# A change to a kernel

A Trainium2 kernel in raw Bass. Each change is traced through the code before it is run; then its result is given, and at the end why.

## The inputs

From the reference program:

~~~python
D_MODEL = 1024
BATCH = 1
SEQ = 512
DEPTH = 2
DEC_BATCH = 8
DEC_SEQ = 4
PAST_LEN = 4096
PAGE_SIZE = 128
N_A_LAYERS = DEPTH // 2
N_B_LAYERS = DEPTH - N_A_LAYERS
CONV_WIDTH = 31
D_FF = 4 * D_MODEL
N_HEADS = 8
QK_NOPE_DIM = 128
QK_ROPE_DIM = 64
V_HEAD_DIM = 128
Q_LORA = 768
KV_LORA = 256
ROPE_BASE = 10000.0
Q_BLOCK = 128
RMS_EPS = 1e-6
LN_EPS = 1e-5
ATTN_SCALE = (QK_NOPE_DIM + QK_ROPE_DIM) ** -0.5
kernel_name = 'yoco_conformer_conv_mla_decoder_step'
_drawn_inputs = setup_inputs
def setup_inputs(seed: int = 0) -> dict:
    key = jax.random.key(seed)
    ks = iter(jax.random.split(key, 40))
    f32 = jnp.float32
    n_pages = PAST_LEN // PAGE_SIZE
    n_used = DEC_BATCH * n_pages
    n_phys = (n_used * 5) // 4
    def nrm(shape, scale):
        return jax.random.normal(next(ks), shape, f32) * scale
    def gain(shape):
        return 1.0 + nrm(shape, 0.05)
    na, nbl = N_A_LAYERS, N_B_LAYERS
    d = D_MODEL
    page_table = jax.random.permutation(next(ks), n_phys)[:n_used].reshape(DEC_BATCH, n_pages).astype(jnp.int32)
    return {
        'x_prompt': nrm((BATCH, SEQ, d), 1.0),
        'x_sample': nrm((DEC_BATCH, DEC_SEQ, d), 1.0),
        'state_conv': nrm((na, DEC_BATCH, CONV_WIDTH - 1, d), 0.5),
        'cache_ckv': nrm((n_phys, PAGE_SIZE, KV_LORA), 1.0),
        'cache_kpe': nrm((n_phys, PAGE_SIZE, QK_ROPE_DIM), 1.0),
        'page_table': page_table,
        'g_mix': gain((DEPTH, d)),
        'g_ffn': gain((DEPTH, d)),
        'w_up': nrm((DEPTH, d, D_FF), d ** -0.5),
        'w_down': nrm((DEPTH, D_FF, d), 0.5 * D_FF ** -0.5),
        'w_pw1': nrm((na, d, 2 * d), d ** -0.5),
        'b_pw1': nrm((na, 2 * d), 0.02),
        'w_dw': nrm((na, CONV_WIDTH, d), CONV_WIDTH ** -0.5),
        'b_dw': nrm((na, d), 0.02),
        'g_cln': gain((na, d)),
        'b_cln': nrm((na, d), 0.02),
        'w_pw2': nrm((na, d, d), d ** -0.5),
        'b_pw2': nrm((na, d), 0.02),
        'g_kv_in': gain((d,)),
        'w_dkv': nrm((d, KV_LORA), d ** -0.5),
        'g_ckv': gain((KV_LORA,)),
        'w_kr': nrm((d, QK_ROPE_DIM), d ** -0.5),
        'w_uk': nrm((KV_LORA, N_HEADS, QK_NOPE_DIM), KV_LORA ** -0.5),
        'w_uv': nrm((KV_LORA, N_HEADS, V_HEAD_DIM), KV_LORA ** -0.5),
        'w_dq': nrm((nbl, d, Q_LORA), d ** -0.5),
        'g_q': gain((nbl, Q_LORA)),
        'w_uq': nrm((nbl, Q_LORA, N_HEADS * QK_NOPE_DIM), Q_LORA ** -0.5),
        'w_qr': nrm((nbl, Q_LORA, N_HEADS * QK_ROPE_DIM), Q_LORA ** -0.5),
        'w_o': nrm((nbl, N_HEADS * V_HEAD_DIM, d), (N_HEADS * V_HEAD_DIM) ** -0.5),
        'g_final': gain((d,)),
    }
def setup_inputs(seed=0):
    import zlib
    import numpy as np
    out = dict(_drawn_inputs(seed))
    spreads = {}
    factors = {'cache_ckv': 2.77,
     'cache_kpe': 5.254,
     'b_pw1': 2.716,
     'b_cln': 4.382,
     'b_pw2': 2.711,
     'g_q': 8.0}
    for name, (base, spread) in spreads.items():
        noise = np.random.default_rng([zlib.crc32(name.encode()), seed]).standard_normal(out[name].shape)
        drawn = base * np.exp(spread * noise) if base else spread * noise
        out[name] = __import__('jax').numpy.asarray(drawn.astype(out[name].dtype))
    for name, factor in factors.items():
        out[name] = (out[name] * factor).astype(out[name].dtype)
    return out
~~~

## The kernel

This version passes the check below. Parts that the changes do not touch are left out, as marked.

~~~python
from contextlib import ExitStack
import concourse.bass as bass
import numpy as np
from concourse import mybir
F32 = mybir.dt.float32
F32R = mybir.dt.float32r
I32 = mybir.dt.int32
ALU = mybir.AluOpType
ACT = mybir.ActivationFunctionType
AX = mybir.AxisListType
P = 128
D = 1024
DC = D // P
NP = 512
NB, NT = 8, 4
NS = NB * NT
T = NP + NS
HALF = T // 2
FF = 4096
# ... lines 20 to 26 stand in the diff
QL, KL = 768, 256
QC, KC = QL // P, KL // P
PAST, PAGE = 4096, 128
PAGES = PAST // PAGE
RPC = 8
CK = P * RPC
CPS = PAST // CK
NCH = NB * CPS
CB = 6
SETS = 4
SK = CK // 2
NSC = NCH // 2
SPB = CPS // 2
SMP_GAP = (DC * T - RPC * KL - RPC * ROPE - SK - SETS * P - 2 * P - 2 * NS - SETS * NS - 2 * SPB * NS
           - 2 * SETS - SETS - 4 - 2 - 2 * (SETS + 1) * SPB - 3 - 4 * (SETS + 1) * SPB)
SCALE = float((P + ROPE) ** -0.5)
BIG = 3.0e38
RMS_EPS, LN_EPS = 1e-6, 1e-5
ROPE_BASE = 10000.0
# ... lines 46 to 57 stand in the diff
class Seq:
    def __init__(self, eng, sem, lag=0, n=0):
        self.eng, self.sem, self.n, self.lag, self.term = eng, sem, n - lag, 0, None
    def __call__(self, k=1):
        self.n += k
        if self.term is not None:
            self.eng.wait_ge(self.sem, self.term + self.n)
        elif self.n > 0:
            self.eng.wait_ge(self.sem, self.n)
# ... lines 67 to 124 left out
def decoder_program(nc, xT, hist, vecs, cons, rope_tab, rows0, page_table, cache_ckv, cache_kpe, w_pw1, w_pw2, w_up, w_down,
# ... lines 126 to 132 left out
    U_PW2, U_KV, U_KR, U_DQ = at_u["pw2", 0, 0], at_u["dkv", 0, 0], at_u["kr", 0, 0], at_u["dq", 0, 0]
    U_WO = at_u["wo", 0, 0]
    ML = [U_PW2 + DC, U_WO + DC]
    MB = [units[m].block for m in ML]
    PER = 2 * DC
    LASTF = [m + (FB - 1) * PER for m in ML]
    with ExitStack() as ctx:
        def sb(name, shape, dt=F32, to=ctx):
            return to.enter_context(nc.sbuf_tensor(name, shape, dt))
        def sem(name):
            return ctx.enter_context(nc.semaphore(name))
        x = sb("x", [P, DC, T])
        mh, ml = sb("mh", [P, DC, T], F32R), sb("ml", [P, DC, T], F32R)
        raw = sb("raw", [P, 2, DC * 2 * P])
        wh, wl = sb("wh", [P, 2, D], F32R), sb("wl", [P, 2, D], F32R)
        t0, t1 = sb("t0", [P, T]), sb("t1", [P, T])
        sq = sb("sq", [P, 2, T])
        acc = sb("acc", [P, T])
        rstd = sb("rstd", [P, T])
        vec, con = sb("vec", [P, NVEC]), sb("con", [P, NCON])
        qs = sb("qs", [P, KC + 2, NB, NS])
        eps = sb("eps", [P, 3])
        v_new = sb("v_new", [NS, KL])
        k_new = sb("k_new", [P, 3, NS])
        rows = sb("rows", [P, NB, CPS], I32)
        pt, r0 = sb("pt", [P, NB], I32), sb("r0", [P, CPS], I32)
        wuv = sb("wuv", [P, KC, NH, P])
        ps = ctx.enter_context(nc.psum_tensor("ps", [P, 8, 512], F32))
        first_half = ExitStack()
        xh, xl = sb("xh", [P, DC, T], F32R, first_half), sb("xl", [P, DC, T], F32R, first_half)
        conv_mem = ExitStack()
# ... lines 164 to 170 stand in the diff
        wuk = sb("wuk", [P, NH, KL], F32, att_mem)
        kh, kl = sb("kh", [P, 3, T], F32R, att_mem), sb("kl", [P, 3, T], F32R, att_mem)
        vh, vl = sb("vh", [P, 4, KL], F32R, att_mem), sb("vl", [P, 4, KL], F32R, att_mem)
        qh, ql = sb("qh", [P, KC, NP], F32R, att_mem), sb("ql", [P, KC, NP], F32R, att_mem)
        pr = sb("pr", [P, 10 * P], F32, att_mem)
        rope = sb("rope", [P, 2, T], F32, att_mem)
# ... lines 177 to 211 left out
        s_vec, s_con, s_hist, s_idx, s_att = (sem(n) for n in ("s_vec", "s_con", "s_hist", "s_idx", "s_att"))
        s_x = [sem(f"s_x{i}") for i in range(4)]
        w_in = [sem("w_in0"), sem("w_in1")]
        w_hi, w_lo = sem("w_hi"), sem("w_lo")
        mm, freed = sem("mm"), sem("freed")
        src, hi, lo = sem("src"), sem("hi"), sem("lo")
        sq_src, sq_out, sq_used = sem("sq_src"), sem("sq_out"), sem("sq_used")
        sum_mm, root, recip = sem("sum_mm"), sem("root"), sem("recip")
        setup = sem("setup")
        dve_at, act_at, pool_at = sem("dve_at"), sem("act_at"), sem("pool_at")
# ... lines 222 to 229 stand in the diff
        vt_mm, vt_hi, vt_lo = sem("vt_mm"), sem("vt_hi"), sem("vt_lo")
        q_hi = sem("q_hi")
        sc_mm, sc_max, pr_exp, pr_out = sem("sc_mm"), sem("sc_max"), sem("pr_exp"), sem("pr_out")
        pt_mm, pt_hi, pt_lo = sem("pt_mm"), sem("pt_hi"), sem("pt_lo")
        pv_mm, pv_hi, pv_lo = sem("pv_mm"), sem("pv_hi"), sem("pv_lo")
        uv_hi = sem("uv_hi")
        c_in = [sem(f"c_in{i}") for i in range(CB)]
        kt_mm, kt_act, kt_dve = sem("kt_mm"), sem("kt_act"), sem("kt_dve")
        ks_mm, ks_max, ks_exp = sem("ks_mm"), sem("ks_max"), sem("ks_exp")
        kp_mm, kp_out = sem("kp_mm"), sem("kp_out")
        ko_mm, ko_out = sem("ko_mm"), sem("ko_out")
        n_mm, n_max, n_exp, n_pt, n_out = (sem(n) for n in ("n_mm", "n_max", "n_exp", "n_pt", "n_out"))
        zeros = sem("zeros")
        e_in, e_diff, e_exp, e_wn, e_fold, e_mm, e_out = (
            sem(n) for n in ("e_in", "e_diff", "e_exp", "e_wn", "e_fold", "e_mm", "e_out"))
        s_mm, s_hi, s_lo = sem("s_mm"), sem("s_hi"), sem("s_lo")
        y_out, y_out2, s_out = sem("y_out"), sem("y_out2"), sem("s_out")
# ... lines 247 to 253 stand in the diff
            return con[:, CON["mask"] + 384 - P * i:CON["mask"] + 512]
        def latents(j):
            return (nat0, nat1)[j % CB][:, :] if j % CB < 2 else nat[:, j % CB - 2, :]
        def rotaries(j):
            return (kp0, kp1)[j % CB][:, :] if j % CB < 2 else kp[:, j % CB - 2, :]
        mask_new = con[:, CON["maskn"]:CON["maskn"] + 2 * NS].rearrange("p (a b) -> p a b", a=2)
        def halves(ap):
            return ap.rearrange("p (a b) -> p a b", a=2)
        def acc_of(u):
            return ps[:, 2 * (u % 2):2 * (u % 2) + 2, 0:HALF]
        def f32(ap):
# ... lines 265 to 271 stand in the diff
            return ps[:, 3 + (b + 1) % 2, 0:KC * NS]
        POFF = [0, P, 3 * P, 6 * P]
        TOFF = [0, 4 * P, 7 * P, 9 * P]
        TW = [4 * P, 3 * P, 2 * P, P]
        def weight(w, u):
            un = units[u]
            return w[:, u % 2, 0:un.nk * un.m].rearrange("p (c m) -> p c m", c=un.nk)
# ... lines 279 to 292 left out
        def _(sp):
# ... lines 294 to 296 left out
            def load(n, split=None, f=None):
                b, name, i = blocks[n], blocks[n]["name"], blocks[n]["n"]
                if split is not None:
                    sp.wait_ge(w_lo, split)
                if name == "pw1":
                    parts = [(j * P, w_pw1[:, j * D + i * P:j * D + (i + 1) * P]) for j in range(2)]
                elif name == "kr":
                    parts = [(j * ROPE, w_kr) for j in range(2)]
                elif name[:2] == "up":
                    parts = [(0, w_up[int(name[2])][:, bass.ds(f * D + i[1] * P, 2 * P)])]
                elif name[:4] == "down":
                    parts = [(0, w_down[int(name[4])][bass.ds(f * D, D), i[1] * P:(i[1] + 2) * P])]
                elif name == "dkv":
                    parts = [(0, w_dkv)]
                else:
                    w = dict(pw2=w_pw2, dq=w_dq, uq=w_uq, qr=w_qr, wo=w_o)[name]
                    parts = [(0, w[:, i * P:i * P + b["cols"]])]
                for col, w in parts:
                    sp.dma_start(place_of(n)[:, :, col:col + w.shape[1]],
                                 w.rearrange("(c p) m -> p c m", p=P)).then_inc(w_in[n % 2], 16)
            def split(n):
                return blocks[n - 2]["last"] + 1 if n >= 2 else None
            sp.dma_start(vec[:, :], vecs).then_inc(s_vec, 16)
            load(0)
            for i in range(4):
                sp.dma_start(x[:, 2 * i:2 * i + 2, :], xT[:, 2 * i:2 * i + 2, :]).then_inc(s_x[i], 16)
            sp.dma_start(con[:, :], cons).then_inc(s_con, 16)
            load(1)
            sp.dma_start(exs[:, :, :, 0:HIST].rearrange("p c b t -> p (c b) t"),
                         hist.rearrange("p c b t -> p (c b) t")).then_inc(s_hist, 16)
# ... lines 327 to 333 stand in the diff
            sp.dma_start(o_convs.rearrange("p c b t -> p (c b) t"),
                         exs[:, :, :, NT:NT + HIST].rearrange("p c b t -> p (c b) t")).then_inc(s_out, 16)
            def mlp(layer):
                with sp.Fori(0, FB - 1) as f:
                    for j in range(DC):
                        load(MB[layer] + j, f * PER + (ML[layer] + 2 * j - 2), f)
                for j in range(DC):
                    n = MB[layer] + (FB - 1) * DC + j
                    load(n, split(n), FB - 1)
            mlp(0)
            sp.wait_ge(s_out, 32)
            sp.dma_start(wuk[:, :, :], w_ukT).then_inc(s_att, 16)
            sp.dma_start(rope[:, :, :], rope_tab).then_inc(s_att, 16)
            for n in range(MB[0] + FB * DC, units[U_WO].block):
                if blocks[n]["name"] == "uq" and blocks[n]["n"] == 0:
                    sp.wait_ge(lo, 5 * DC + FB * DC + 4)
                    sp.dma_start(o_ckv, kv[:, 0:KC, :]).then_inc(s_out, 16)
                    sp.dma_start(o_kpe, kv[0:ROPE, KC, :]).then_inc(s_out, 16)
# ... lines 352 to 355 left out
            for c in range(DC - YP):
                if c < YP:
                    sp.wait_ge(y_out2, c + 1)
                    sp.dma_start(o_y[:, DC - YP + c, :], yo[:, DC - YP + c, :]).then_inc(s_out, 16)
                sp.wait_ge(y_out, c + 1)
                sp.dma_start(o_y[:, c, :], yo[:, c, :]).then_inc(s_out, 16)
            sp.wait_ge(s_out, 64 + 16 * DC)
        @block.gpsimd
        def _(pool):
            pf = nc.gpsimd
            def low(u, written=None):
                pool.wait_ge(w_hi, u + 1 if written is None else written)
                pf.tensor_tensor(weight(wl, u), weight_raw(u), f32(weight(wh, u)), ALU.subtract).then_inc(w_lo, 1)
            def mlp(layer):
                with pool.Fori(0, FB - 1) as i:
                    for j in range(PER):
# ... lines 372 to 381 stand in the diff
            pool.wait_ge(zeros, 2)
            pool.wait_ge(s_idx, 32)
            for k in range(CPS):
                pf.tensor_scalar(rows[:, :, k], pt[:, :], float(PAGE // RPC), None, ALU.mult).then_inc(pool_at, 1)
# ... lines 386 to 410 stand in the diff
            ck = cache_ckv.rearrange("n (s r) l -> (n s) (r l)", r=RPC)
            kk = cache_kpe.rearrange("n (s r) l -> (n s) (r l)", r=RPC)
            def gather(j):
                if j >= CB:
                    pool.wait_ge(ko_mm, 1 + (j - CB) // 2 + 1)
                at = rows[:, j // CPS, j % CPS:j % CPS + 1]
                pf.indirect_dma_start(latents(j), None, ck, bass.IndirectOffsetOnAxis(ap=at, axis=0)
# ... lines 418 to 420 left out
            for u in range(LASTF[0] + PER, U_WO):
                low(u)
                if u == ABS[NH - 1][-1]:
                    pool.wait_ge(pool_at, CPS + NB)
                    pool.wait_ge(mm, PROJ[NH - 1] + 1)
# ... lines 426 to 430 left out
            pf.memset(fold_new[:, :, :], 0.0).then_inc(zeros, 1)
            pool.wait_ge(zeros, 3)
            pf.memset(e_g[:, SETS, :, 0], -BIG).then_inc(zeros, 1)
            pool.wait_ge(zeros, 4)
            pf.memset(e_g[:, SETS, :, 1], 0.0).then_inc(zeros, 1)
            pool.wait_ge(zeros, 5)
# ... lines 437 to 446 left out
            for c in range(DC - YP, DC):
                pf.tensor_tensor(yo[:, c, :], yo[:, c, :], rstd[:, :], ALU.mult).then_inc(y_out2, 1)
        @block.scalar
        def _(act):
            af = nc.scalar
            src_, lo_sq, root_in = Seq(act, src), Seq(act, sq_used, 2), Seq(act, sum_mm)
            sq_in, gate_ = Seq(act, sq_src), Seq(act, gate_in)
            own = Seq(act, act_at)
            def load_roots():
                af.activation(eps[:, 2:3], eps[:, 0:1], ACT.Sqrt).then_inc(act_at, 1)
                own()
            def high(u, landed=None, over=None):
# ... lines 459 to 463 left out
                if u >= 2:
                    act.wait_ge(mm, u - 1 if over is None else over)
                af.activation(weight(wh, u), weight_raw(u), ACT.Copy).then_inc(w_hi, 1)
# ... lines 467 to 469 left out
            def split_hi(dst, a, scale=1.0):
                af.activation(dst, a, ACT.Copy, scale=scale).then_inc(hi, 1)
            nsq = [0]
            def square(a):
                lo_sq()
                af.activation(sq[:, nsq[0] % 2, :], a, ACT.Square).then_inc(sq_out, 1)
                nsq[0] += 1
            def root_of(dim, e=0, to=None):
                root_in()
                af.activation(halves(to or rstd[:, :]), SUMS, ACT.Sqrt, bias=eps[:, e:e + 1],
                              scale=1.0 / dim).then_inc(root, 1)
            def rotate():
                for k in range(4):
                    af.activation(t1[32 * k:32 * k + 32, :], t0[32 * (k ^ 1):32 * (k ^ 1) + 32, :], ACT.Copy).then_inc(rot, 1)
# ... lines 484 to 488 left out
            for c in range(DC):
                if c % 2 == 0:
                    act.wait_ge(s_x[c // 2], 16)
                split_hi(xh[:, c, :], x[:, c, :], V("g_mix0", c))
            for c in range(DC):
                square(x[:, c, :])
            ahead(0)
            root_of(D)
            act.wait_ge(s_con, 16)
# ... lines 498 to 515 stand in the diff
                t = (t0, t1)[c % 2][:, :]
                af.activation(t, t, ACT.Silu, bias=V("b_cln", c), scale=V("g_cln", c)).then_inc(act_at, 1)
                own()
                split_hi(mh[:, c, :], t)
            def new_x(u, dst, g):
                ahead(u)
# ... lines 522 to 546 left out
            act.wait_ge(mm, U_KV)
# ... lines 548 to 568 left out
            af.activation(k_new[:, :, :], kv[:, :, NP:T], ACT.Copy).then_inc(kcopy, 1)
# ... lines 570 to 667 left out
            af.activation(pn[:, :, :].rearrange("p a b -> p (a b)"), ps[0:NS, 5, 0:2 * P], ACT.Copy).then_inc(n_out, 1)
            keys(0, (8,))
            for i in range(NSC):
# ... lines 671 to 678 left out
                af.activation(pts[:, :, :].rearrange("p a b -> p (a b)"), ps[:, 5, :], ACT.Copy).then_inc(kp_out, 1)
# ... lines 680 to 685 left out
            af.activation(mh[:, :, NP:T], ps[:, 5, 0:NH * NS].rearrange("p (h s) -> p h s", s=NS), ACT.Copy).then_inc(s_hi, 1)
# ... lines 687 to 690 left out
            for c in range(DC):
# ... lines 692 to 695 left out
                af.activation(yo[:, c, :], x[:, c, :], ACT.Copy, scale=V("g_final", c)).then_inc(y_in, 1)
            root_of(D)
        @block.vector
        def _(dve):
            df = nc.vector
            hi_, sq_, root_, own = Seq(dve, hi), Seq(dve, sq_out), Seq(dve, root), Seq(dve, dve_at)
            nsq = [0]
            def link(ins):
                ins.then_inc(dve_at, 1)
                own()
            nlo = [0]
            def low(dst, a, high, scale=None):
                nlo[0] += 1
                hi_()
                if scale is None:
                    df.tensor_tensor(dst, a, f32(high), ALU.subtract).then_inc(lo, 1)
                else:
                    df.scalar_tensor_tensor(dst, a, scale, f32(high), ALU.mult, ALU.subtract).then_inc(lo, 1)
            def low_done():
                dve.wait_ge(lo, nlo[0])
            def add_square(begin):
                sq_()
                a = sq[:, nsq[0] % 2, :]
                if begin:
                    df.tensor_copy(acc[:, :], a).then_inc(sq_used, 1)
                else:
                    df.tensor_tensor(acc[:, :], acc[:, :], a, ALU.add).then_inc(sq_used, 1)
                nsq[0] += 1
                dve.wait_ge(sq_used, nsq[0])
            def reciprocal(to=None):
                root_()
                r = to or rstd[:, :]
                link(df.reciprocal(r, r))
            def scaled(u, dst):
                dve.wait_ge(mm, u + 1)
                df.tensor_tensor(halves(dst), acc_of(u), halves(rstd[:, :]), ALU.mult).then_inc(freed, 1)
                dve.wait_ge(freed, u + 1)
# ... lines 733 to 738 stand in the diff
            for c in range(DC):
                add_square(c == 0)
            reciprocal()
            dve.wait_ge(s_hist, 16)
            dve.wait_ge(s_con, 16)
            def gates(c):
                scaled(2 * c, t0[:, :])
                dve.wait_ge(mm, 2 * c + 2)
                df.tensor_tensor(halves(t1[:, :]), acc_of(2 * c + 1), halves(rstd[:, :]), ALU.mult).then_inc(gate_in, 1)
                dve.wait_ge(gate_in, c + 1)
                dve.sem_inc(freed, 1)
            def gated(c):
                dve.wait_ge(gate, c + 1)
                df.scalar_tensor_tensor(ext[:, c, HIST:], t0[:, 0:NP], V("b_pw1", c), t1[:, 0:NP], ALU.add, ALU.mult).then_inc(u_out, 1)
# ... lines 753 to 796 stand in the diff
                    low_done()
                    normed_v(c + 1)
                low(ml[:, c, :], (t0, t1)[c % 2][:, :], mh[:, c, :])
            def new_x(u, dst, high, g, bias=None):
                c = units[u].n
                dve.wait_ge(mm, u + 1)
                if bias is None:
                    df.tensor_tensor(halves(x[:, c, :]), acc_of(u), halves(x[:, c, :]), ALU.add).then_inc(freed, 1)
                else:
                    df.scalar_tensor_tensor(halves(x[:, c, :]), acc_of(u), V(bias, c), halves(x[:, c, :]), ALU.add, ALU.add).then_inc(freed, 1)
# ... lines 807 to 812 left out
            def up(u, j, over=None):
                over = u + 1 if over is None else over
                dve.wait_ge(mm, over)
                df.tensor_tensor(halves(t0[:, :]), acc_of(u), halves(rstd[:, :]), ALU.mult).then_inc(freed, 1)
                dve.wait_ge(freed, over)
                df.scalar_tensor_tensor(t1[:, :], t0[:, :], 0.0, t0[:, :], ALU.max, ALU.mult).then_inc(src, 1)
                low(ml[:, j, :], t1[:, :], mh[:, j, :])
            def down(u, c, over=None):
                dve.wait_ge(mm, u + 1 if over is None else over)
                df.tensor_tensor(halves(x[:, c, :]), acc_of(u), halves(x[:, c, :]), ALU.add).then_inc(freed, 1)
# ... lines 823 to 844 left out
            def turn(dst):
# ... lines 846 to 848 left out
                df.tensor_tensor(t1[:, :], t1[:, :], sin, ALU.mult).then_inc(dve_at, 1)
                df.tensor_tensor(t0[:, :], t0[:, :], cos, ALU.mult).then_inc(dve_at, 1)
                own(2)
                df.tensor_tensor(dst, t0[:, :], t1[:, :], ALU.add).then_inc(src, 1)
# ... lines 853 to 860 left out
            for c in range(KC):
                df.scalar_tensor_tensor(kv[:, c, :], kv[:, c, :], V("g_ckv", c), rk[:, :], ALU.mult, ALU.mult).then_inc(src, 1)
# ... lines 863 to 948 left out
            def collect(b):
# ... lines 950 to 952 left out
                at, g = SPB * (b % 2), NS * (b % SETS)
# ... lines 954 to 985 left out
            df.tensor_scalar(nmxn[:, :], stn[:, :, 0], -SCALE, None, ALU.mult).then_inc(n_max, 2)
            keys(0, (5, 7, 9))
            for i in range(NSC):
# ... lines 989 to 999 left out
                df.tensor_scalar(nmx[:, i % SETS:i % SETS + 1], m, -SCALE, None, ALU.mult).then_inc(ks_max, 1)
# ... lines 1001 to 1007 left out
            df.tensor_tensor(ml[:, :, NP:T], ps[:, 5, 0:NH * NS].rearrange("p (h s) -> p h s", s=NS), f32(mh[:, :, NP:T]), ALU.subtract).then_inc(s_lo, 1)
# ... lines 1009 to 1012 left out
            for c in range(DC):
                u = LASTF[1] + DC + c
                dve.wait_ge(mm, u + 1)
                df.tensor_tensor(halves(x[:, c, :]), acc_of(u), halves(x[:, c, :]), ALU.add).then_inc(freed, 1)
                add_square(c == 0)
            dve.wait_ge(y_in, 2 * DC)
            reciprocal()
            dve.sem_inc(recip, 1)
            for c in range(DC - YP):
                df.tensor_tensor(yo[:, c, :], yo[:, c, :], rstd[:, :], ALU.mult).then_inc(y_out, 1)
        @block.tensor
        def _(pe):
            tf = nc.tensor
            lo_, root_ = Seq(pe, lo), Seq(pe, root, 1)
            nsum = [0]
            def begin(u, split=None, free=None):
                pe.wait_ge(w_lo, u + 1 if split is None else split)
                if u >= 2:
                    pe.wait_ge(freed, u - 1 if free is None else free)
            def product(u, ah, al, fresh=False, split=None, free=None, cols=None):
                begin(u, split, free)
                hw, lw = weight(wh, u), weight(wl, u)
                nk = units[u].nk
                cols = cols or [(h, slice(h * HALF, (h + 1) * HALF), HALF) for h in range(2)]
                for k in range(nk):
                    if fresh:
                        lo_()
                    for n, (w, a) in enumerate(((hw, ah), (hw, al), (lw, ah))):
                        for bank, part, width in cols:
                            m = tf.matmul(ps[:, 2 * (u % 2) + bank, 0:width], w[:, k, :], a[:, k, part],
                                          start=(k == 0 and n == 0), stop=(k == nk - 1 and n == 2))
                m.then_inc(mm, 1)
            def sums():
                nsum[0] += 1
                pe.wait_ge(sq_used, sum(NORMS[:nsum[0]]))
                root_()
                for h in range(2):
                    m = tf.matmul(ps[:, 6 + h, 0:HALF], ones, acc[:, h * HALF:(h + 1) * HALF], start=True, stop=True)
                m.then_inc(sum_mm, 1)
            def run(u0, n, ah, al, fresh=True):
                for j in range(n):
                    product(u0 + j, ah, al, fresh and j == 0)
# ... lines 1055 to 1071 stand in the diff
            product(1, xh, xl)
# ... lines 1073 to 1097 stand in the diff
                for j in range(1, DC):
                    product(ML[layer] + j, ah, al)
                with pe.Fori(0, FB - 1) as i:
                    lo_.enter(i, DC)
                    for j in range(DC):
                        u = ML[layer] + DC + j
                        product(u, mh, ml, j == 0, i * PER + (u + 1), i * PER + (u - 1))
# ... lines 1105 to 1140 left out
            def rotary_scores(h, i):
# ... lines 1142 to 1148 left out
                tf.matmul(out, xl[r, QC, q], kh[r, 2, 0:n], start=False, stop=True).then_inc(sc_mm, 1)
# ... lines 1150 to 1155 left out
            pe.wait_ge(root, 6)
# ... lines 1157 to 1297 left out
            pe.wait_ge(e_out, NB)
# ... lines 1299 to 1308 left out
def kernel(x_prompt, x_sample, state_conv, cache_ckv, cache_kpe, page_table, g_mix, g_ffn, w_up, w_down,
           w_pw1, b_pw1, w_dw, b_dw, g_cln, b_cln, w_pw2, b_pw2, g_kv_in, w_dkv, g_ckv, w_kr, w_uk, w_uv,
           w_dq, g_q, w_uq, w_qr, w_o, g_final):
    import concourse.bacc as bacc
    from concourse.bass_utils import run_bass_kernel_spmd as run_kernel
    n = np.asarray
    features = lambda a: n(a).reshape(-1, P).T
    tokens = np.concatenate([n(x_prompt)[0], n(x_sample).reshape(NS, D)], 0)
# ... lines 1317 to 1323 stand in the diff
    sign = np.where((np.arange(P) // 32) % 2 == 0, -1.0, 1.0)[:, None]
    tri = np.where(np.arange(P)[None, :] <= np.arange(P)[:, None], BIG, -BIG)
# ... lines 1326 to 1334 stand in the diff
        hist=n(state_conv)[0].transpose(2, 0, 1).reshape(DC, P, NB, HIST).transpose(1, 0, 2, 3),
        vecs=vecs, cons=cons, rope_tab=np.stack([np.cos(angle), np.sin(angle) * sign], 1).astype(np.float32), rows0=rows0.astype(np.int32),
        page_table=np.repeat(n(page_table).T, P // PAGES, 0),
        cache_ckv=n(cache_ckv), cache_kpe=n(cache_kpe), w_pw1=n(w_pw1)[0], w_pw2=n(w_pw2)[0], w_up=n(w_up),
        w_down=n(w_down), w_dkv=n(w_dkv), w_kr=n(w_kr), w_dq=n(w_dq)[0], w_uq=n(w_uq)[0], w_qr=n(w_qr)[0],
        w_ukT=n(w_uk).transpose(2, 1, 0), w_uv=n(w_uv), w_o=n(w_o)[0])
    outs = dict(o_y=(P, DC, T), o_convp=(P, DC, HIST), o_convs=(P, DC, NB, HIST), o_ckv=(P, KC, T), o_kpe=(ROPE, T))
    nc = bacc.Bacc("TRN2", target_bir_lowering=False, num_devices=1, dynamic_dma_scratch_size=4096)
    ins = {k: np.ascontiguousarray(a) for k, a in ins.items()}
# ... lines 1344 to 1355 left out
~~~

## The check

Each version is built for the chip and then run in the instruction-level simulator with its race detector on. The run must end, and the outputs must be finite and agree with the reference within bounds. A version can fail by a data race, a semaphore race, a deadlock, NaN or inf, wrong values, a read of memory that it has not written, or a refusal by the build. The simulator fills memory that was never written with NaN and refuses most reads of bytes that still belong to an earlier tile.

## Change 1, to the kernel above

~~~diff
--- before.py
+++ after.py
@@ -20,7 +20,11 @@
 FB = FF // D
 TAPS = 31
 HIST = TAPS - 1
-TP = [8] * (DC - 2) + [12, 15]
+QUARTERS = 4
+QT = NP // QUARTERS
+SB = 32
+EARLY = DC // 2
+STAT_AFTER = {EARLY: (0, 1, 4), EARLY + 1: (2, 5), EARLY + 2: (3, 6), EARLY + 3: (7,)}
 YP = 3
 NH = 8
 ROPE = 64
@@ -46,12 +50,12 @@
 VEC, at = {}, 0
 for name, n in (("g_mix0", DC), ("g_ffn0", DC), ("g_kv", DC), ("g_mix1", DC), ("g_ffn1", DC), ("g_final", DC),
                 ("b_pw1", 2 * DC), ("b_dw", DC), ("g_cln", DC), ("b_cln", DC), ("b_pw2", DC), ("g_ckv", KC),
-                ("g_q", QC), ("w_dw", DC * TAPS)):
+                ("g_q", QC), ("w_dw", DC * TAPS), ("b_dw4", DC * QUARTERS)):
     VEC[name] = at
     at += n
 NVEC = at
 CON, at = {}, 0
-for name, n in (("ident", P), ("ones", P), ("mask", NP), ("maskn", 2 * NS), ("ident32", NS)):
+for name, n in (("ident", P), ("ones", P), ("mask", NP), ("maskn", 2 * NS), ("ident4", SB)):
     CON[name] = at
     at += n
 NCON = at
@@ -164,7 +168,11 @@
         ext = sb("ext", [P, DC, HIST + NP], F32, conv_mem)
         exs = sb("exs", [P, DC, NB, HIST + NT], F32, conv_mem)
         v = sb("v", [P, DC, T], F32, conv_mem)
-        diag = sb("diag", [P, 2, max(TP), P], F32, conv_mem)
+        diag = sb("diag", [P, 2, TAPS, SB], F32, conv_mem)
+        vst = sb("vst", [P, 2, P // SB, QT], F32, conv_mem)
+        mean, acc2 = sb("mean", [P, T], F32, conv_mem), sb("acc2", [P, T], F32, conv_mem)
+        invd = sb("invd", [P, P], F32, conv_mem)
+        sm, var, rs = sb("sm", [P, 5, 2], F32, conv_mem), sb("var", [P, 5], F32, conv_mem), sb("rs", [P, 5], F32, conv_mem)
         tap = sb("tap", [P, NB, NT, TAPS], F32, conv_mem)
         conv_mem.close()
         att_mem = ExitStack()
@@ -222,8 +230,10 @@
         gate_in, gate = sem("gate_in"), sem("gate")
         u_out = sem("u_out")
         diag_out, conv_mm, conv_used = sem("diag_out"), sem("conv_mm"), sem("conv_used")
-        taps_s = sem("taps_s")
-        mean_mm = sem("mean_mm")
+        v_in = sem("v_in")
+        half_sum, half_mm, mean_out = sem("half_sum"), sem("half_mm"), sem("mean_out")
+        stat_in, mean_mm, small_mm, var_out, rs_out, rs_mm = (
+            sem(n) for n in ("stat_in", "mean_mm", "small_mm", "var_out", "rs_out", "rs_mm"))
         y_in = sem("y_in")
         rot = sem("rot")
         kcopy = sem("kcopy")
@@ -247,7 +257,8 @@
         ident = con[:, CON["ident"]:CON["ident"] + P]
         ones = con[:, CON["ones"]:CON["ones"] + P]
         cos, sin = rope[:, 0, :], rope[:, 1, :]
-        ident32 = con[0:NS, CON["ident32"]:CON["ident32"] + NS]
+        ident4 = con[:, CON["ident4"]:CON["ident4"] + SB]
+        ident32 = ident4[0:NS, :]
         def V(name, c=0):
             return vec[:, VEC[name] + c:VEC[name] + c + 1]
         def mask_prompt(i):
@@ -265,7 +276,10 @@
             return ap.bitcast(F32)
         RING = (0, 1, 2, 7)
         SUMS = ps[:, 6:8, 0:HALF]
-        CONV = ps[:, 4, :]
+        CONV = ps[:, 4:8, 0:QT]
+        RELAY = 16 * QUARTERS * P // SB
+        blocks5 = [slice(j * P, (j + 1) * P) for j in range(4)] + [slice(T - P, T)]
+        RSTD = ps[:, 4:6, :].rearrange("p a b -> p (a b)")[:, 0:T]
         def keys_at(n):
             return ps[:, RING[n % 4], :]
         def folded_at(b):
@@ -327,7 +341,17 @@
             sp.dma_start(pt[:, :], page_table).then_inc(s_idx, 16)
             sp.dma_start(r0[:, :], rows0).then_inc(s_idx, 16)
             sp.dma_start(wuv[:, :, :, :], w_uv.rearrange("(c p) h v -> p c h v", p=P)).then_inc(s_att, 16)
-            for n in range(2, MB[0]):
+            def relay(c):
+                sp.wait_ge(conv_used, c + 1)
+                for i in range(P // SB):
+                    for j in range(QUARTERS):
+                        sp.dma_start(v[SB * i:SB * (i + 1), c, j * QT:(j + 1) * QT],
+                                     vst[SB * j:SB * (j + 1), c % 2, i, :]).then_inc(v_in, 16)
+            load(2, split(2))
+            for c in range(DC):
+                load(c + 3, split(c + 3))
+                relay(c)
+            for n in range(DC + 3, MB[0]):
                 load(n, split(n))
             sp.wait_ge(u_out, 2 * DC)
             sp.dma_start(o_convp, ext[:, :, NP:NP + HIST]).then_inc(s_out, 16)
@@ -372,10 +396,20 @@
                         low(ML[layer] + j, i * PER + (ML[layer] + j + 1))
                 for j in range(PER):
                     low(LASTF[layer] + j)
+            def diagonals(c):
+                pool.wait_ge(s_con, 16)
+                if c >= 2:
+                    pool.wait_ge(conv_mm, c - 1)
+                w = vec[:, VEC["w_dw"] + c * TAPS:VEC["w_dw"] + (c + 1) * TAPS]
+                pf.tensor_tensor(diag[:, c % 2, :, :], ident4.unsqueeze(1).to_broadcast([P, TAPS, SB]),
+                                 w.unsqueeze(2).to_broadcast([P, TAPS, SB]), ALU.mult).then_inc(diag_out, 1)
             low(0)
             low(1)
             low(2)
-            pool.wait_ge(w_lo, 3)
+            low(3)
+            diagonals(0)
+            pool.wait_ge(diag_out, 1)
+            pool.wait_ge(w_lo, 4)
             pf.memset(qs[64:128, KC, :, :], 0.0).then_inc(zeros, 1)
             pool.wait_ge(zeros, 1)
             pf.memset(qs[0:64, KC + 1, :, :], 0.0).then_inc(zeros, 1)
@@ -386,25 +420,12 @@
             pool.wait_ge(pool_at, CPS)
             for b in range(NB):
                 pf.tensor_tensor(rows[:, b, :], rows[:, b, :], r0[:, :], ALU.add).then_inc(pool_at, 1)
-            pool_n = CPS + NB
             for c in range(DC):
                 if c > 0:
                     low(2 * c + 2)
-                low(2 * c + 3)
-                pool.wait_ge(u_out, 2 * c + 2)
-                w = vec[:, VEC["w_dw"] + c * TAPS:VEC["w_dw"] + (c + 1) * TAPS].unsqueeze(1).to_broadcast([P, NB, TAPS])
-                if c > 0:
-                    pool.wait_ge(taps_s, c)
-                for t in range(NT):
-                    pf.tensor_tensor(tap[:, :, t, :], exs[:, c, :, t:t + TAPS], w, ALU.mult).then_inc(pool_at, 1)
-                pool_n += NT
-                pool.wait_ge(pool_at, pool_n)
-                for n in (16, 8, 4, 2, 1):
-                    m = min(n, TAPS - n)
-                    pf.tensor_tensor(tap[:, :, :, 0:m], tap[:, :, :, 0:m], tap[:, :, :, n:n + m], ALU.add).then_inc(pool_at, 1)
-                    pool_n += 1
-                    pool.wait_ge(pool_at, pool_n)
-                pf.tensor_scalar(v[:, c, NP:T], tap[:, :, :, 0].rearrange("p b t -> p (b t)"), V("b_dw", c), None, ALU.add).then_inc(taps_s, 1)
+                    low(2 * c + 3)
+                if c + 1 < DC:
+                    diagonals(c + 1)
             for u in range(2 * DC + 2, ML[0]):
                 low(u)
             mlp(0)
@@ -498,18 +519,20 @@
             for c in range(DC):
                 if c > 0:
                     ahead(2 * c)
-                if c >= 2:
-                    act.wait_ge(conv_mm, c - 1)
-                for k in range(TP[c]):
-                    af.activation(diag[:, c % 2, k, :], ident, ACT.Copy, scale=V("w_dw", c * TAPS + k)).then_inc(diag_out, 1)
                 ahead(2 * c + 1)
+                for k in STAT_AFTER.get(c - 2, ()):
+                    sq_in()
+                    square(v[:, k, :])
                 gate_()
                 af.activation(t1[:, :], t1[:, :], ACT.Sigmoid, bias=V("b_pw1", DC + c)).then_inc(gate, 1)
             load_roots()
-            for c in range(DC):
-                sq_in()
-                square(v[:, c, :])
-            root_of(D, 1)
+            for c in (DC - 2, DC - 1):
+                for k in STAT_AFTER[c]:
+                    sq_in()
+                    square(v[:, k, :])
+            root_in()
+            act.wait_ge(var_out, 1)
+            af.activation(rs[:, :], var[:, :], ACT.Sqrt, bias=eps[:, 1:2], scale=1.0).then_inc(root, 1)
             y_ = Seq(act, y_in)
             for c in range(DC):
                 y_()
@@ -733,6 +756,7 @@
             df.memset(eps[:, 0:1], RMS_EPS).then_inc(setup, 1)
             df.memset(eps[:, 1:2], LN_EPS).then_inc(setup, 1)
             link(df.memset(ext[:, :, 0:HIST], 0.0))
+            link(df.memset(invd[:, :], 1.0 / D))
             dve.wait_ge(s_vec, 16)
             for c in range(DC):
                 low(xl[:, c, :], x[:, c, :], xh[:, c, :], V("g_mix0", c))
@@ -753,44 +777,84 @@
                 df.scalar_tensor_tensor(exs[:, c, :, HIST:], t0[:, NP:T].rearrange("p (b t) -> p b t", t=NT), V("b_pw1", c),
                                         t1[:, NP:T].rearrange("p (b t) -> p b t", t=NT), ALU.add, ALU.mult).then_inc(u_out, 1)
                 dve.wait_ge(u_out, 2 * c + 2)
-            def taps(c, some):
-                for k in some:
-                    w = V("w_dw", c * TAPS + k)
-                    dst, a = (v[:, c, 0:NP], sq[:, 0, 0:NP])[(k - TP[c]) % 2], ext[:, c, k:k + NP]
-                    if k > TP[c]:
-                        dve.wait_ge(dve_at, own.n - (k > TP[c] + 1))
-                    if k == TP[c]:
-                        ins = df.tensor_scalar(dst, a, w, V("b_dw", c), ALU.mult, ALU.add)
-                    elif k == TP[c] + 1:
-                        ins = df.tensor_scalar(dst, a, w, None, ALU.mult)
-                    else:
-                        ins = df.scalar_tensor_tensor(dst, a, w, dst, ALU.mult, ALU.add)
-                    ins.then_inc(dve_at, 1)
-                    own.n += 1
+            def sample_taps(c):
+                w = vec[:, VEC["w_dw"] + c * TAPS:VEC["w_dw"] + (c + 1) * TAPS].unsqueeze(1).to_broadcast([P, NB, TAPS])
+                for t in range(NT):
+                    df.tensor_tensor(tap[:, :, t, :], exs[:, c, :, t:t + TAPS], w, ALU.mult).then_inc(dve_at, 1)
+                own(NT)
+                vs = v[:, c, NP:T]
+                link(df.tensor_reduce(vs.rearrange("p (b t) -> p b t", t=NT), tap[:, :, :, :], AX.X, ALU.add))
+                link(df.tensor_scalar(vs, vs, V("b_dw", c), None, ALU.add))
+            def evict(c):
+                dve.wait_ge(conv_mm, c + 1)
+                if c >= 2:
+                    dve.wait_ge(v_in, RELAY * (c - 1))
+                bias = vec[:, VEC["b_dw4"] + c * QUARTERS:VEC["b_dw4"] + (c + 1) * QUARTERS].unsqueeze(2).to_broadcast([P, QUARTERS, QT])
+                df.tensor_tensor(vst[:, c % 2, :, :], CONV, bias, ALU.add).then_inc(conv_used, 1)
+            def add_to(total, a, begin):
+                if begin:
+                    link(df.tensor_copy(total, a))
+                else:
+                    link(df.tensor_tensor(total, total, a, ALU.add))
+            def square_to(total, begin):
+                sq_()
+                a = sq[:, nsq[0] % 2, :]
+                if begin:
+                    df.tensor_copy(total, a).then_inc(sq_used, 1)
+                else:
+                    df.tensor_tensor(total, total, a, ALU.add).then_inc(sq_used, 1)
+                nsq[0] += 1
+                dve.wait_ge(sq_used, nsq[0])
+            def statistics(c):
+                dve.wait_ge(v_in, RELAY * (c + 1))
+                if c < EARLY:
+                    add_to(acc[:, :], v[:, c, :], c == 0)
+                    if c == EARLY - 1:
+                        dve.sem_inc(half_sum, 1)
+                    return
+                if c == EARLY:
+                    dve.wait_ge(half_mm, 1)
+                    df.tensor_scalar(halves(mean[:, :]), SUMS, 1.0 / (EARLY * P), None, ALU.mult).then_inc(mean_out, 1)
+                    dve.wait_ge(mean_out, 1)
+                for k in STAT_AFTER[c]:
+                    df.tensor_tensor(v[:, k, :], v[:, k, :], mean[:, :], ALU.subtract).then_inc(sq_src, 1)
+                    nsub[0] += 1
+                    dve.wait_ge(sq_src, nsub[0])
+                    add_to(acc[:, :], v[:, k, :], k == 0)
+                    square_to(acc2[:, :], k == 0)
+            nsub = [0]
             gates(0)
             gated(0)
-            for c in range(DC):
-                third = (TAPS - TP[c]) // 3
-                taps(c, range(TP[c], TP[c] + third))
+            sample_taps(0)
+            for c in range(DC):
+                if c > 0:
+                    statistics(c - 1)
                 if c + 1 < DC:
                     gates(c + 1)
-                taps(c, range(TP[c] + third, TP[c] + 2 * third))
-                if c + 1 < DC:
                     gated(c + 1)
-                taps(c, range(TP[c] + 2 * third, TAPS))
-                dve.wait_ge(dve_at, own.n)
-                link(df.tensor_tensor(v[:, c, 0:NP], v[:, c, 0:NP], sq[:, 0, 0:NP], ALU.add))
-                dve.wait_ge(conv_mm, c + 1)
-                df.tensor_tensor(v[:, c, 0:NP], v[:, c, 0:NP], CONV, ALU.add).then_inc(conv_used, 1)
+                    sample_taps(c + 1)
+                evict(c)
+            statistics(DC - 1)
+            dve.sem_inc(stat_in, 1)
+            def centred(c):
+                df.tensor_tensor(halves(v[:, c, :]), halves(v[:, c, :]), SUMS, ALU.subtract).then_inc(sq_src, 1)
             dve.wait_ge(mean_mm, 1)
-            link(df.tensor_scalar(halves(t0[:, :]), SUMS, 1.0 / D, None, ALU.mult))
-            for c in range(DC):
-                df.tensor_tensor(v[:, c, :], v[:, c, :], t0[:, :], ALU.subtract).then_inc(sq_src, 1)
-            nsq[0] += DC
-            sq_(DC)
-            reciprocal()
+            for c in range(3):
+                centred(c)
+            dve.wait_ge(small_mm, 1)
+            link(df.tensor_scalar(sm[:, :, :], ps[:, 4, 0:10].rearrange("p (a b) -> p a b", b=2), 1.0 / D, None, ALU.mult))
+            link(df.tensor_tensor(var[:, :], sm[:, :, 0], sm[:, :, 0], ALU.mult))
+            df.tensor_tensor(var[:, :], sm[:, :, 1], var[:, :], ALU.subtract).then_inc(var_out, 1)
+            for c in range(3, 5):
+                centred(c)
+            root_()
+            df.reciprocal(rs[:, :], rs[:, :]).then_inc(rs_out, 1)
+            for c in range(5, DC):
+                centred(c)
+            dve.wait_ge(rs_mm, 1)
+            dve.wait_ge(sq_src, 2 * DC)
             def normed_v(c):
-                df.tensor_tensor((t0, t1)[c % 2][:, :], v[:, c, :], rstd[:, :], ALU.mult).then_inc(y_in, 1)
+                df.tensor_tensor((t0, t1)[c % 2][:, :], v[:, c, :], RSTD, ALU.mult).then_inc(y_in, 1)
             normed_v(0)
             for c in range(DC):
                 if c + 1 < DC:
@@ -1055,17 +1119,34 @@
                     if j == 0:
                         sums()
             def tap_products(c):
-                pe.wait_ge(diag_out, sum(TP[:c + 1]))
+                pe.wait_ge(diag_out, c + 1)
                 pe.wait_ge(u_out, 2 * (c + 1))
                 if c > 0:
                     pe.wait_ge(conv_used, c)
-                for k in range(TP[c]):
-                    m = tf.matmul(CONV, diag[:, c % 2, k, :], ext[:, c, k:k + NP], start=(k == 0), stop=(k == TP[c] - 1))
+                for k in range(TAPS):
+                    for i in range(P // SB):
+                        for j in range(QUARTERS):
+                            part = slice(SB * i, SB * (i + 1))
+                            m = tf.matmul(ps[SB * j:SB * (j + 1), 4 + i, 0:QT], diag[part, c % 2, k, :],
+                                          ext[part, c, j * QT + k:(j + 1) * QT + k], start=(k == 0), stop=(k == TAPS - 1))
                 m.then_inc(conv_mm, 1)
-            def total(a, first, last):
+            def total(matrix, a):
                 for h in range(2):
-                    m = tf.matmul(ps[:, 6 + h, 0:HALF], ones, a[:, h * HALF:(h + 1) * HALF], start=first, stop=last)
+                    m = tf.matmul(ps[:, 6 + h, 0:HALF], matrix, a[:, h * HALF:(h + 1) * HALF], start=True, stop=True)
                 return m
+            def product_pair(u, ah, al):
+                begin(u)
+                begin(u + 1)
+                for k in range(DC):
+                    lo_()
+                    for w_ in (u, u + 1):
+                        hw, lw = weight(wh, w_), weight(wl, w_)
+                        for n, (w, a) in enumerate(((hw, ah), (hw, al), (lw, ah))):
+                            for h in range(2):
+                                m = tf.matmul(ps[:, 2 * (w_ % 2) + h, 0:HALF], w[:, k, :], a[:, k, h * HALF:(h + 1) * HALF],
+                                              start=(k == 0 and n == 0), stop=(k == DC - 1 and n == 2))
+                        if k == DC - 1:
+                            m.then_inc(mm, 1)
             product(0, xh, xl, True)
             pe.wait_ge(s_con, 16)
             sums()
@@ -1073,25 +1154,33 @@
             for c in range(DC):
                 if c + 1 < DC:
                     product(2 * c + 2, xh, xl)
+                    if c == EARLY:
+                        pe.wait_ge(half_sum, 1)
+                        pe.wait_ge(conv_used, c)
+                        total(ones, acc).then_inc(half_mm, 1)
                     product(2 * c + 3, xh, xl)
+                if c == 0:
+                    root_()
+                if c == EARLY:
+                    pe.wait_ge(mean_out, 1)
                 tap_products(c)
-                if c == 1:
-                    root_()
-                if c > 0:
-                    pe.wait_ge(conv_used, c)
-                    pe.wait_ge(taps_s, c)
-                    total(v[:, c - 1, :], c == 1, False)
-            pe.wait_ge(conv_used, DC)
-            pe.wait_ge(taps_s, DC)
-            total(v[:, DC - 1, :], False, True).then_inc(mean_mm, 1)
-            for c in range(DC):
-                pe.wait_ge(sq_out, DC + c + 1)
-                total(sq[:, c % 2, :], c == 0, c == DC - 1).then_inc(sq_used, 1)
+            pe.wait_ge(stat_in, 1)
+            total(invd[:, :], acc).then_inc(mean_mm, 1)
+            for j, b in enumerate(blocks5):
+                for e, a in enumerate((acc, acc2)):
+                    m = tf.matmul(ps[:, 4, 2 * j + e:2 * j + e + 1], a[:, b], ones[:, 0:1], start=True, stop=True)
+            m.then_inc(small_mm, 1)
             nsum[0] += 1
-            pe.wait_ge(sq_used, 2 * DC)
             pe.sem_inc(sum_mm, 1)
-            for c in range(DC):
-                product(U_PW2 + c, mh, ml, c == 0)
+            pe.wait_ge(rs_out, 1)
+            for j in range(5):
+                at = slice(0, P) if j < 4 else slice(P - NS, P)
+                m = tf.matmul(RSTD[:, j * P:j * P + (P if j < 4 else NS)], rs[:, j:j + 1].to_broadcast([P, P]), ident[:, at],
+                              start=True, stop=True)
+            m.then_inc(rs_mm, 1)
+            product_pair(U_PW2, mh, ml)
+            for c in range(2, DC):
+                product(U_PW2 + c, mh, ml)
             def mlp(layer, ah, al):
                 product(ML[layer], ah, al, True)
                 sums()
@@ -1317,7 +1406,8 @@
     vecs = np.concatenate(
         [features(a) for a in (n(g_mix)[0], n(g_ffn)[0], g_kv_in, n(g_mix)[1], n(g_ffn)[1], g_final, n(b_pw1)[0],
                                n(b_dw)[0], n(g_cln)[0], n(b_cln)[0], n(b_pw2)[0], g_ckv, n(g_q)[0])]
-        + [n(w_dw)[0].reshape(TAPS, DC, P).transpose(2, 1, 0).reshape(P, DC * TAPS)], 1)
+        + [n(w_dw)[0].reshape(TAPS, DC, P).transpose(2, 1, 0).reshape(P, DC * TAPS),
+           np.tile(n(b_dw)[0].reshape(DC * QUARTERS, SB).T, (P // SB, 1))], 1)
     inv = (1.0 / (ROPE_BASE ** (np.arange(0, ROPE, 2, dtype=np.float32) / np.float32(ROPE)))).astype(np.float32)
     pos = np.concatenate([np.arange(NP), np.tile(PAST + np.arange(NT), NB)]).astype(np.float32)
     angle = np.tile(inv[:, None] * pos[None, :], (4, 1)).astype(np.float32)
@@ -1326,9 +1416,8 @@
     q = np.arange(NS)
     new = np.concatenate([np.concatenate([np.where((q[None, :] // NT == b) & (q[None, :] % NT <= q[:, None] % NT), BIG, -BIG)
                                           for b in range(SETS * n, SETS * (n + 1))], 0) for n in range(2)], 1)
-    pad = lambda a: np.concatenate([a, np.zeros((P - a.shape[0], a.shape[1]))], 0)
     cons = np.concatenate([np.eye(P), np.ones((P, P)),
-                           np.full((P, NP - P), BIG), tri, new, pad(np.eye(NS))], 1).astype(np.float32)
+                           np.full((P, NP - P), BIG), tri, new, np.tile(np.eye(SB), (P // SB, 1))], 1).astype(np.float32)
     rows0 = ((np.arange(P) % 4) * 4)[:, None] + np.arange(CPS)[None, :]
     ins = dict(
         xT=tokens.T.reshape(DC, P, T).transpose(1, 0, 2),
~~~

### Trace

1. The diff in order.
- Constants: `TP` goes; `QT=128`, `SB=32`, `EARLY=4` and `STAT_AFTER` (keys 4 to 7) arrive. `VEC` gains 32 columns; `ident32` becomes `ident4`.
- Buffers: `diag` reshaped to `[P,2,31,32]`; `vst`, `mean`, `acc2`, `invd`, `sm`, `var`, `rs` are new.
- Semaphores: `taps_s` goes; `v_in`, `half_sum`, `half_mm`, `mean_out`, `stat_in`, `small_mm`, `var_out`, `rs_out`, `rs_mm` are new.
- `CONV` is now banks 4 to 7, 128 columns each; `RSTD` lies in banks 4 and 5; `SUMS` stays in banks 6 and 7.
- sync: `relay(c)` moves `vst` to `v` by DMA, interleaved with `load(c + 3)`.
- gpsimd: `diagonals(c)` replaces the sample taps; `low(3)` comes earlier.
- scalar: `diag` copies go; squares of `v` are interleaved; the variance root is taken on `rs`.
- vector: `sample_taps`, `evict`, `statistics`, `centred` and `RSTD` reads.
- tensor: 32x32-tiled tap matmuls, the early `total`, small statistics, the `RSTD` broadcast, `product_pair`.
- host: `b_dw4` and `ident4` tables.

2. Space. `diag` falls from 2*15*128*4 = 15360 to 2*31*32*4 = 7936 bytes. Added: 4096 (`vst`), 4352 (`mean`, `acc2`), 512 (`invd`), 80 small, and 128 in `vec`. Net growth is about 1.7 KiB. The full total cannot be formed from the printed lines, since the allocations after `conv_mem` are partly left out.

3. Tiled matmuls. `ps[SB * j:SB * (j + 1), 4 + i, 0:QT]` takes weights and data from partitions 32i to 32i+31. Could two row tiles hit one bank? Row tile i always writes bank 4+i, so row tiles use different banks; column tiles j share a bank on different quadrants. The Trainium skill's PSUM page forbids different row tiles in one bank and allows different column tiles. Each quadrant opens its own group with `start=(k == 0)`, and zero regions are per bank and quadrant. The largest column read is 3*128+30+128 = 542 = HIST+NP. Legal.

4. Relay counts. Each `relay(c)` issues 4*4 DMAs of 16, so 256, and `RELAY = 16*4*128//32 = 256`. Can relay c+1 fill the count that `statistics(c)` waits for? `relay(c+1)` waits `conv_used` c+2, which `evict(c+1)` gives, and `statistics(c)` precedes `evict(c+1)` on the vector queue. The count 256(c+1) can therefore only be the full sum. `vst` slot reuse at c >= 2 waits 256(c-1). Consistent.

5. First trip, c=0. Tensor: product(0), sums, product(1), product(2), product(3), then `root_()` reaches root 1, so the scalar read of banks 6 and 7 is finished before `tap_products(0)` writes there. `diag_out` 1 comes from `diagonals(0)`, after `low(3)`. `u_out` 2 comes from `gated(0)`. Vector: `gates(0)`, `gated(0)`, `sample_taps(0)`, then in trip 0 `gates(1)`, `gated(1)`, `sample_taps(1)`, `evict(0)`, which waits `conv_mm` 1. `gates(1)` needs mm 4, which precedes the taps. Trip 0 completes. The body of `ahead` is left out; the change does not touch it.

6. Loads. `load(c+3)` waits for the low parts of block c+1; at c=0 that is `w_lo` 4, given by the early `low(3)`. At c=1 it is 6, from `low(5)`, behind `diagonals(1)`, which waits on nothing but `s_con`. For c+1 >= 2, `diagonals(c+1)` waits `conv_mm` c, an earlier tap trip. The loads form no cycle by themselves.

7. Middle trip, c=4 = `EARLY`. On the tensor queue:
- `product(10)`;
- `pe.wait_ge(half_sum, 1)`, `pe.wait_ge(conv_used, 4)`, then `total(ones, acc).then_inc(half_mm, 1)` into banks 6 and 7;
- `product(11)`;
- `if c == EARLY: pe.wait_ge(mean_out, 1)`;
- `tap_products(4)`, whose last matmul raises `conv_mm` to 5.

Is `half_sum` available? Vector trip 4 begins with `statistics(3)`; 3 < 4, the last add is made, and `c == EARLY - 1` increments it. It waits v_in 1024, from `relay(3)`, after `evict(3)` in trip 3. So the early total runs, and `half_mm` becomes 1.

8. Who raises `mean_out`? The only increment is in `statistics`: `if c == EARLY: dve.wait_ge(half_mm, 1)` followed by the `tensor_scalar(halves(mean[:, :]), SUMS, ...).then_inc(mean_out, 1)`. With argument 4, that call is made by `statistics(c - 1)` at vector trip c=5. The rest of vector trip 4 is `gates(5)`, `gated(5)`, `sample_taps(5)`, `evict(4)`. `evict(4)` opens with `dve.wait_ge(conv_mm, 5)`.

Does something let the vector queue pass `evict(4)`? `conv_mm` is incremented only by `m.then_inc(conv_mm, 1)` in `tap_products`, once per call. After trips 0 to 3 it is 4. The fifth is `tap_products(4)`, standing behind `wait_ge(mean_out, 1)` with the semaphore at 0. The vector queue is in order, so `statistics(4)` cannot overtake `evict(4)`.

A second link says the same: even `statistics(4)` opens with `dve.wait_ge(v_in, RELAY * 5)`, whose relay waits `conv_used` 5, which needs `evict(4)`.

9. Can `gates(5)` fail to matter here? It needs mm for units 10 and 11; both products precede the `mean_out` wait, so the vector queue does reach `evict(4)` and stops there. The scalar queue's squares start only at c=6 and raise neither semaphore. The cycle is tensor → `mean_out` → vector → `conv_mm` → tensor, independent of timing.

10. Remaining places, briefly. Single-input PSUM reads by vector in `evict`, `centred` and `normed_v` take one PSUM tensor each. `RSTD` column 512 starts bank 5 exactly, so no broadcast matmul crosses a bank. `invd` and `eps` are memset before use; `ident4` and `b_dw4` are supplied. `pe.wait_ge(rs_out, 1)` follows the small statistics in bank 4, already read into `sm`. No earlier fault is met before trip 4.

11. Weighing. Trips 0 to 3 are ordered, counts agree, and operands appear legal. In trip 4 the tensor queue waits for a mean that the vector queue computes only one trip later, after an eviction that needs the tensor queue. That holds on every schedule, so the forecast is that the run stops there without finishing.

Verdict before the run: it deadlocks (chance of passing: 3 in 100).

### Result

The version deadlocked.

~~~text
DeadlockException: Deadlock detected!
simulate(): machine quiescent with 9 timeline(s) still parked — deadlock:
  Core 0: DVE waits for PE, PE waits for DVE.
  The program has branches, so an instruction said to be still to come may never run.
  Core 0: DVE is stuck at I-2779 (EventSemaphore, just before kernel.py:793): conv_mm (Sem132) is 4 and must be >= 5. PE I-7835 (Matmult, kernel.py:1130) would add 1, but comes 497 instructions after I-7338, where PE is stuck; 3 more instructions would add to it.
  Core 0: PE is stuck at I-7338 (EventSemaphore, just before kernel.py:1130): mean_out (Sem137) is 0 and must be >= 1. DVE I-2783 (TensorScalarPtr, kernel.py:817) would add 1, but comes 3 instructions after I-2779, where DVE is stuck.
  Core 0: SP is stuck at I-153 (DMACopy, kernel.py:348): conv_used (Sem133) is 4 and must be >= 5. DVE I-2780 (TensorTensor, kernel.py:793) would add 1, but comes 1 instruction after I-2779, where DVE is stuck; 3 more instructions would add to it.
  Core 0: ACT is stuck at I-1199 (Activation, kernel.py:487): mm (Sem113) is 12 and must be >= 13. PE I-7885 (Matmult, kernel.py:1106) would add 1, but comes 546 instructions after I-7338, where PE is stuck; 128 more instructions would add to it.
  Core 0: PL is stuck at I-539 (TensorTensor, kernel.py:404): conv_mm (Sem132) is 4 and must be >= 5. PE I-7835 (Matmult, kernel.py:
~~~

## Trying a fix

Step 8 found this cycle. PE at I-7338 is its `mean_out` wait, 0 against 1; DVE at I-2779 is `evict(4)`, with `conv_mm` 4 against 5. A repair must make the mean between `half_mm` and `evict(4)`, keeping the guard on banks 6 and 7.

~~~diff
--- before.py
+++ after.py
@@ -813,8 +813,4 @@
                         dve.sem_inc(half_sum, 1)
                     return
-                if c == EARLY:
-                    dve.wait_ge(half_mm, 1)
-                    df.tensor_scalar(halves(mean[:, :]), SUMS, 1.0 / (EARLY * P), None, ALU.mult).then_inc(mean_out, 1)
-                    dve.wait_ge(mean_out, 1)
                 for k in STAT_AFTER[c]:
                     df.tensor_tensor(v[:, k, :], v[:, k, :], mean[:, :], ALU.subtract).then_inc(sq_src, 1)
@@ -834,4 +830,8 @@
                     gated(c + 1)
                     sample_taps(c + 1)
+                if c == EARLY:
+                    dve.wait_ge(half_mm, 1)
+                    df.tensor_scalar(halves(mean[:, :]), SUMS, 1.0 / (EARLY * P), None, ALU.mult).then_inc(mean_out, 1)
+                    dve.wait_ge(mean_out, 1)
                 evict(c)
             statistics(DC - 1)
~~~

`half_mm` needs only `product(10)`, `half_sum` and `conv_used` 4, all available before `evict(4)`, so `mean_out` opens `tap_products(4)` and `conv_mm` reaches 5. The mean is still read before banks 6 and 7 are reused. No count or space changes. The later squares appear to pair with vector trips 5 to 7. The main risk is a hidden fault: `centred` adds eight to `sq_src`, and later users of it may stand in left-out lines. Chance of passing: 77 in 100.

The patched version passed the check.

The run confirms that the cycle is gone and that the later `sq_src` counts hold under the check; the patched version was not run on a chip. The patch cures the fault, drops no wait and keeps the early mean. It adds no order for `evict(4)`: that call waits for `conv_mm` 5, which already came only after the `mean_out` wait. The "must" before the patch is too strict: moving the early total and the `mean_out` wait on the tensor queue to trip 5, ahead of `tap_products(5)`, would also break the printed cycle and keep the guard on the banks, since `statistics(4)` precedes `evict(5)`. That was not run. "vector trips 5 to 7" covers three of the four `STAT_AFTER` keys; `statistics(DC - 1)` follows the loop. The forecast's risk was a guess at left-out lines.

## Why change 1 failed

The code and the message give the deciding rule: a queue parked at a wait cannot reach its own later increment. Before the change there was no early mean: the vector queue read `SUMS` only after its loop, behind `mean_mm`, and `CONV` was bank 4 alone, so no tap product had to wait for a mean. A chip would hang too: the Trainium skill's page on hangs lists unsatisfiable semaphore waits as a cause. That was not run.

The trace in hindsight. The forecast was right. Steps 7 and 8 decided it, and the second link in step 8 shows as well: sync waits for `conv_used` 5. One wording in step 3 is off: 542 is the end of the slice, and the largest column read is 541. The result settles step 9: DVE did get past `gates(5)`, since it is parked at the later wait of `evict(4)`, with `mm` at 12. The relay total of 256 and the growth of about 1.7 KiB recount correctly. Step 5 set aside the left-out body of `ahead`; the cycle did not turn on it. The patched version passed, so the first fault hid no second one that the check finds.

To carry over. When a software-pipelined loop on one queue handles item c - 1 in trip c, check for each new cross-engine semaphore the trip in which it is raised against the trip in which the other queue waits. Check also that no earlier wait on the raising queue needs work behind that wait.
